# A change to a kernel

A Trainium2 kernel in Tile. Each change is traced through the code before it is run; then its result is given, and at the end why.

## The inputs

From the reference program:

~~~python
D_MODEL = 1024
BATCH = 1
SEQ = 256
DEPTH = 2
N_EVEN = (DEPTH + 1) // 2
N_ODD = DEPTH // 2
N_Q_HEADS = 8
N_KV_HEADS = 2
HEAD_DIM = 64
Q_GROUP = N_Q_HEADS // N_KV_HEADS
WINDOW = 128
ATTN_BLOCK = 128
ALIBI_MAX = 8.0
CONV_WIDTH_B = D_MODEL // 2
CONV_GROUPS_B = 8
CONV_K_B = 3
Q_DIM = N_Q_HEADS * HEAD_DIM
KV_DIM = N_KV_HEADS * HEAD_DIM
EVEN_IN = Q_DIM + 2 * KV_DIM + 3 * CONV_WIDTH_B
EVEN_MIX = Q_DIM + CONV_WIDTH_B
EVEN_SPLITS = (Q_DIM, Q_DIM + KV_DIM, Q_DIM + 2 * KV_DIM, Q_DIM + 2 * KV_DIM + CONV_WIDTH_B, Q_DIM + 2 * KV_DIM + 2 * CONV_WIDTH_B)
LRU_WIDTH = D_MODEL
LRU_HEADS = 8
LRU_HEAD_DIM = LRU_WIDTH // LRU_HEADS
CONV_K_C = 4
LRU_C = 8.0
D_FF = (D_MODEL * 7) // 2
N_EXPERTS = 8
TOP_K = 2
MOE_BLOCK = 128
NORM_EPS = 1e-6
NEG_INF = -1e30
kernel_name = 'hybrid_swa_shortconv_rglru_moe'
~~~

The reference program's inputs, by name, type and shape:

~~~text
x: float32 [1, 256, 1024]
norm_mix: float32 [2, 1024]
norm_ffn: float32 [2, 1024]
hy_w_in: float32 [1, 1024, 2304]
hy_q_gain: float32 [1, 64]
hy_k_gain: float32 [1, 64]
hy_sinks: float32 [1, 8]
hy_conv_w: float32 [1, 3, 512]
hy_w_out: float32 [1, 1024, 1024]
rg_w_in: float32 [1, 1024, 2048]
rg_conv_w: float32 [1, 4, 1024]
rg_conv_b: float32 [1, 1024]
rg_gate_a_w: float32 [1, 8, 128, 128]
rg_gate_a_b: float32 [1, 1024]
rg_gate_x_w: float32 [1, 8, 128, 128]
rg_gate_x_b: float32 [1, 1024]
rg_lambda: float32 [1, 1024]
rg_w_out: float32 [1, 1024, 1024]
ffn_w_gate: float32 [1, 1024, 3584]
ffn_w_up: float32 [1, 1024, 3584]
ffn_w_down: float32 [1, 3584, 1024]
moe_router: float32 [1, 1024, 8]
moe_w_gate: float32 [1, 8, 1024, 3584]
moe_w_up: float32 [1, 8, 1024, 3584]
moe_w_down: float32 [1, 8, 3584, 1024]
~~~

## The kernel

This version passes the check below. Lines that stand in the diff are not repeated here, as marked.

~~~python
from contextlib import ExitStack
import numpy as np
import concourse.bass as bass
import concourse.tile as tile
from concourse import mybir
from concourse.masks import make_identity
F32 = mybir.dt.float32
F32R = mybir.dt.float32r
I32 = mybir.dt.int32
U32 = mybir.dt.uint32
AF = mybir.ActivationFunctionType
OP = mybir.AluOpType
AX = mybir.AxisListType
PSUM = bass.MemoryType.PSUM
P = 128
S = 256
D = 1024
KC = D // P
DFF = 3584
NF = DFF // 512
NE = 8
# ... lines 22 to 66 stand in the diff
for _k, _c in CHUNKS:
    OFF[_k] = (_o, _c)
    _o += _c * P
NW = _o
def body(ctx, tc, x_d, w_d, prm_d, bv_d, rt_d, out_d):
# ... lines 72 to 84 stand in the diff
        return f"{s}_{uid[0]}"
    def b8(dt=F32R):
        return t8.tile([P, 2048], dt, tag="b8", name=nm("b8"))
    def b4(dt=F32):
# ... lines 89 to 124 stand in the diff
        T.matmul(o, a[0], b[1], start=False, stop=False)
        T.matmul(o, a[1], b[0], start=False, stop=last)
    def rsqrt(ss, n, inv):
        v, y, z = s16(), s16(), s16()
        v, y, z = v[:, :n], y[:, :n], z[:, :n]
        V.tensor_scalar(v, ss, inv, EPS, OP.mult, OP.add)
        V.tensor_scalar(y.bitcast(I32), v.bitcast(I32), 1, None, OP.logical_shift_right)
        V.tensor_scalar(y.bitcast(I32), y.bitcast(I32), -1, 0x5F3759DF, OP.mult, OP.add)
        V.tensor_scalar(v, v, -0.5, None, OP.mult)
        for _ in range(3):
            V.tensor_mul(z, y, y)
# ... lines 136 to 199 stand in the diff
    G.affine_select(dm, dm, pattern=[[1, S]], compare_op=OP.is_ge, fill=1e33, base=-1, channel_multiplier=-1)
    qg = cst.tile([P, HD], F32, name="qg")
# ... lines 202 to 257 stand in the diff
                T.matmul(pp[i % 2][:, (i // 2) * nk:(i // 2 + 1) * nk], qT[o:o + HD, h // 2, ts_],
                         kT[o:o + HD, kv, 0:nk], start=True, stop=True)
            for i in range(4):
                V.scalar_tensor_tensor(sc[:, i, :], dm[:, S - nk:S], -(2.0 ** -(g0 + i + 1)),
                                       pp[i % 2][:, (i // 2) * nk:(i // 2 + 1) * nk], OP.mult, OP.add)
            mx, den, es = s16(), s16(), s16()
            mx, den, es = mx[:, 0:4], den[:, 0:4], es[:, 0:4]
            V.tensor_reduce(mx, sc, AX.X, OP.max)
            V.tensor_tensor(mx, mx, sink[:, g0:g0 + 4], OP.max)
            V.tensor_sub(es, sink[:, g0:g0 + 4], mx)
            V.tensor_scalar(mx, mx, -1.0, None, OP.mult)
            A.activation(es, es, AF.Exp)
            for h in range(4):
                A.activation(sc[:, h, :], sc[:, h, :], AF.Exp, bias=mx[:, h:h + 1], accum_out=den[:, h:h + 1])
# ... lines 272 to 342 stand in the diff
    V.reciprocal(z8, z8)
    V.tensor_mul(z8, z8, u8)
    V.tensor_mul(y8, z8, z8)
    V.memset(q8, 2.0 / 19)
    for k in range(17, 0, -2):
        V.tensor_mul(q8, q8, y8)
        V.tensor_scalar(q8, q8, 2.0 / k, None, OP.add)
    V.tensor_mul(q8, q8, z8)
    V.tensor_scalar(z8, lam, -1.0, 0.0, OP.mult, OP.max)
# ... lines 352 to 369 stand in the diff
            V.tensor_scalar(xc[:, h, :], xb[:, h, :], col("cwr", n * 4 + 3), col("cb", n), OP.mult, OP.add)
            for k in (2, 1, 0):
                V.scalar_tensor_tensor(xc[:, h, 3 - k:S], xb[:, h, 0:S - 3 + k], col("cwr", n * 4 + k),
# ... lines 373 to 383 stand in the diff
                mm3(q, (gh[:, c], gl[:, c]), (xh[:, hh], xl[:, hh]), True, True)
                A.activation(o[:, hh], q, AF.Sigmoid, bias=col(bk, 4 * i + h))
        for h in range(4):
            hh = slice(h * S, (h + 1) * S)
            V.tensor_scalar(r[:, hh], r[:, hh], nsp[:, 4 * i + h:4 * i + h + 1], None, OP.mult)
        av, th = b4(), b4()
        A.activation(av, r, AF.Exp)
        A.activation(th, r, AF.Tanh)
        V.tensor_mul(r, av, av)
# ... lines 393 to 399 stand in the diff
        for h in range(4):
# ... lines 401 to 471 stand in the diff
        if base:
            rk = sm.tile([P, 2, NE], F32, tag="rk", name=nm("rk"))
            V.tensor_scalar(rk, rank, -float(base), None, OP.add)
# ... lines 475 to 489 stand in the diff
                    if on_act:
# ... lines 491 to 543 stand in the diff
                A.activation(sg, pg, AF.Sigmoid)
                V.tensor_mul(sg, pg, sg)
                V.tensor_mul(sg, pu, sg)
# ... lines 547 to 566 stand in the diff
    with tc.If(most > P):
        experts(P)
        store()
def _lay_out(i):
    f32 = np.float32
# ... lines 572 to 603 stand in the diff
    def cols(k, a):
# ... lines 605 to 621 stand in the diff
    arrays = _lay_out(inputs)
# ... lines 623 to 631 stand in the diff
~~~

## The check

Each version is built for the chip and then run in the instruction-level simulator with its race detector on. The run must end, and the outputs must be finite and agree with the reference within bounds. A version can fail by a data race, a semaphore race, a deadlock, NaN or inf, wrong values, a read of memory that it has not written, or a refusal by the build. The simulator fills memory that was never written with NaN and refuses most reads of bytes that still belong to an earlier tile. Tile gives a tile its slot at its first write; tiles of one tag take their slots in the order in which the code first writes them, while other ready work may be reordered; a deadlock over slots is found when the kernel is built.

## Change 1, to the kernel above

~~~diff
--- before.py
+++ after.py
@@ -22,45 +22,38 @@
 NH = 8
 HD = 64
 EPS = 1e-6
+N_RING = 8
+N_HL = 5
+PRIO = 150
 PRM = {}
 _n = 0
-for _k, _c in (("cwb", 12), ("cwr", 32), ("cb", 8), ("gab", 8), ("gxb", 8), ("lam", 8)):
+for _k, _c in (("nm0", 8), ("nf0", 8), ("nm1", 8), ("nf1", 8), ("cwb", 12), ("cwr", 32), ("cb", 8),
+               ("gab", 8), ("gxb", 8), ("lam", 8)):
     PRM[_k] = _n
     _n += _c
 NPRM = _n
-BV = {"nm0": 0, "nf0": 1024, "nm1": 2048, "nf1": 3072, "qg": 4096, "kg": 4160, "sink": 4224}
-NBV = 4232
+NBV = 2 * HD + NH
 def _chunks():
-    c = []
-    for i in range(2):
-        c.append((f"qkv{i}", 3072))
+    c = [(f"qkv{i}", 1536) for i in range(4)]
     for i in range(4):
-        c.append((f"cub{i}", 3072))
-    for i in range(2):
-        c.append((f"wo{i}", 4096))
+        c += [(f"cu{i}", 2048), (f"b{i}", 1024)]
+    c += [(f"wo{i}", 2048) for i in (2, 3, 0, 1)]
     for f in range(NF):
-        c.append((f"fg{f}", 4096))
-        c.append((f"fu{f}", 4096))
+        for i in range(2):
+            c += [(f"fg{f}_{i}", 2048), (f"fu{f}_{i}", 2048)]
         if f:
-            c.append((f"fd{f - 1}", 4096))
-    c.append((f"fd{NF - 1}", 4096))
-    for i in range(2):
-        c.append((f"rx{i}", 4096))
-    c.append(("rg", 2048))
-    for i in range(2):
-        c.append((f"ry{i}", 4096))
-    for i in range(2):
-        c.append((f"ro{i}", 4096))
-    prev = None
+            c += [(f"fd{f - 1}_{i}", 2048) for i in range(2)]
+    c += [(f"fd{NF - 1}_{i}", 2048) for i in range(2)]
+    c += [("rx0", 2048), ("rx1", 2048), ("rg", 2048), ("rx2", 2048), ("rx3", 2048)]
+    c += [(f"ry{i}", 2048) for i in range(4)]
+    c += [(f"ro{i}", 2048) for i in range(4)]
+    prev = []
     for e in range(NE):
         for f in range(NF):
-            c.append((f"mg{e}_{f}", 4096))
-            c.append((f"mu{e}_{f}", 4096))
-            if prev:
-                c.append(prev)
-            prev = (f"md{e}_{f}", 4096)
-    c.append(prev)
-    return c
+            c += [(f"m{m}{e}_{f}_{i}", 2048) for m in "gu" for i in range(2)]
+            c += prev
+            prev = [(f"md{e}_{f}_{i}", 2048) for i in range(2)]
+    return c + prev
 CHUNKS = _chunks()
 OFF = {}
 _o = 0
@@ -72,13 +65,13 @@
     nc = tc.nc
     V, A, T, G = nc.vector, nc.scalar, nc.tensor, nc.gpsimd
     cst = ctx.enter_context(tc.tile_pool(name="cst", bufs=1))
-    ring = ctx.enter_context(tc.tile_pool(name="ring", bufs=4))
-    hl = ctx.enter_context(tc.tile_pool(name="hl", bufs=3))
+    ring = ctx.enter_context(tc.tile_pool(name="ring", bufs=N_RING))
+    hl = ctx.enter_context(tc.tile_pool(name="hl", bufs=N_HL))
     t8 = ctx.enter_context(tc.tile_pool(name="t8", bufs=4))
     t4 = ctx.enter_context(tc.tile_pool(name="t4", bufs=8))
     t2 = ctx.enter_context(tc.tile_pool(name="t2", bufs=6))
-    sm = ctx.enter_context(tc.tile_pool(name="sm", bufs=4))
-    psp = ctx.enter_context(tc.tile_pool(name="psp", bufs=2, space=PSUM))
+    sm = ctx.enter_context(tc.tile_pool(name="sm", bufs=12))
+    psp = ctx.enter_context(tc.tile_pool(name="psp", bufs=8, space=PSUM))
     uid = [0]
     def nm(s):
         uid[0] += 1
@@ -89,36 +82,40 @@
         return t4.tile([P, 1024], dt, tag="b4", name=nm("b4"))
     def b2(dt=F32):
         return t2.tile([P, 512], dt, tag="b2", name=nm("b2"))
-    def s16(n=16, dt=F32):
-        return sm.tile([P, n], dt, tag=f"s{n}", name=nm("s"))
-    def ps(tag):
-        return psp.tile([P, 512], F32, tag=tag, name=nm("ps" + tag))
-    x_sb = cst.tile([P, 2, D], F32, name="x_sb")
-    for t in range(2):
-        nc.sync.dma_start(x_sb[:, t, :], x_d[t * P:(t + 1) * P, :])
+    def b1(dt=F32):
+        return t2.tile([P, S], dt, tag="b1", name=nm("b1"), bufs=6)
+    def s16():
+        return sm.tile([P, 16], F32, tag="s16", name=nm("s"))
+    def ps():
+        return psp.tile([P, 512], F32, tag="ps", name=nm("ps"))
+    def k3(ap, k=KC):
+        return ap.rearrange("p (k s) -> p k s", k=k)
+    x_sb = cst.tile([P, KC, S], F32, name="x_sb")
     prm = cst.tile([P, NPRM], F32, name="prm")
+    small = cst.tile([P, NBV], F32, name="small")
+    rt = cst.tile([P, KC * NE], F32, name="rt")
     nc.scalar.dma_start(prm, prm_d)
-    small = cst.tile([P, NBV - 4096], F32, name="small")
-    nc.scalar.dma_start(small, bv_d[0:1, 4096:NBV].partition_broadcast(P))
-    rt = cst.tile([P, KC * NE], F32, name="rt")
+    for i in range(4):
+        nc.sync.dma_start(x_sb[:, 2 * i:2 * i + 2, :], x_d[:, i * 512:(i + 1) * 512].rearrange("p (k s) -> p k s", k=2))
+    nc.scalar.dma_start(small, bv_d[0:1, :].partition_broadcast(P))
+    nc.scalar.dma_start(rt, rt_d)
     def col(k, i):
         return prm[:, PRM[k] + i:PRM[k] + i + 1]
     ident = cst.tile([P, P], F32, name="ident")
     make_identity(nc, ident)
-    def load_gain(k):
-        g = b4()
-        nc.scalar.dma_start(g, bv_d[0:1, BV[k]:BV[k] + D].partition_broadcast(P))
-        return g
+    ones = cst.tile([P, P], F32, name="ones")
+    G.memset(ones, 1.0)
     def load(k):
         o, n = OFF[k]
-        w = ring.tile([P, 4096], F32, tag="w", name=nm("w"))
+        w = ring.tile([P, 2048], F32, tag="w", name=nm("w"))
         nc.sync.dma_start(w[:, :n], w_d[o:o + n * P].rearrange("(p n) -> p n", p=P))
         return w
-    def split(src, n):
-        h = hl.tile([P, 2048], F32R, tag="H", name=nm("H"))
-        l = hl.tile([P, 2048], F32R, tag="L", name=nm("L"))
-        A.activation(h[:, :n], src, AF.Copy)
-        V.tensor_sub(l[:, :n], src, h[:, :n].bitcast(F32))
+    def split(src, n=1024):
+        h = hl.tile([P, 1024], F32R, tag="H", name=nm("H"))
+        l = hl.tile([P, 1024], F32R, tag="L", name=nm("L"))
+        with tc.high_priority(offset=PRIO):
+            A.activation(h[:, :n], src, AF.Copy)
+            V.tensor_sub(l[:, :n], src, h[:, :n].bitcast(F32))
         return h, l
     def mm3(o, a, b, first, last):
         T.matmul(o, a[0], b[0], start=first, stop=False)
@@ -136,64 +133,81 @@
             V.tensor_mul(z, z, v)
             V.scalar_tensor_tensor(y, z, 1.5, y, OP.add, OP.mult)
         return y
-    def norm(t, g):
-        sq, ss = b4(), s16()
-        A.activation(sq, x_sb[:, t, :], AF.Square, accum_out=ss[:, 0:1])
-        r = rsqrt(ss[:, 0:1], 1, 1.0 / D)
-        h = b4()
-        V.scalar_tensor_tensor(h, x_sb[:, t, :], r[:, 0:1], g, OP.mult, OP.mult)
-        return h
     def hl_of(src, oh, ol):
         A.activation(oh, src, AF.Copy)
         V.tensor_sub(ol, src, oh.bitcast(F32))
-    def norm_T(g):
+    def scaled(gk):
         th, tl = b8(), b8()
-        th3 = th.rearrange("p (k s) -> p k s", k=KC)
-        tl3 = tl.rearrange("p (k s) -> p k s", k=KC)
+        th, tl = k3(th), k3(tl)
+        for k in range(KC):
+            A.activation(th[:, k, :], x_sb[:, k, :], AF.Copy, scale=col(gk, k))
+            V.scalar_tensor_tensor(tl[:, k, :], x_sb[:, k, :], col(gk, k), th[:, k, :].bitcast(F32),
+                                   OP.mult, OP.subtract)
+        return th, tl
+    def norm_factor(spread=True):
+        tot = b1(F32)
+        for k in range(KC):
+            if k == 0:
+                A.activation(tot, x_sb[:, k, :], AF.Square)
+            else:
+                sq = b1(F32)
+                A.activation(sq, x_sb[:, k, :], AF.Square)
+                G.tensor_add(tot, tot, sq)
+        p = ps()
         for t in range(2):
-            h = norm(t, g)
-            for i in range(2):
-                p = ps("a")
-                for k in range(4):
-                    T.transpose(p[:, k * P:(k + 1) * P], h[:, (4 * i + k) * P:(4 * i + k + 1) * P], ident)
-                hl_of(p.rearrange("p (k s) -> p k s", k=4),
-                      th3[:, 4 * i:4 * i + 4, t * P:(t + 1) * P], tl3[:, 4 * i:4 * i + 4, t * P:(t + 1) * P])
-        return th3, tl3
+            T.matmul(p[:, t:t + 1], tot[:, t * P:(t + 1) * P], ones[:, 0:1], start=True, stop=True)
+        r = cst.tile([P, 2], F32, name=nm("r"))
+        y = rsqrt(p[:, 0:2], 2, 1.0 / D)
+        V.tensor_copy(r, y)
+        if not spread:
+            return r, None
+        dg = b1(F32)
+        p = ps()
+        for t in range(2):
+            V.tensor_scalar(dg[:, t * P:(t + 1) * P], ident, y[:, t:t + 1], None, OP.mult)
+            T.matmul(p[:, t * P:(t + 1) * P], ones, dg[:, t * P:(t + 1) * P], start=True, stop=True)
+        rs = b1(F32)
+        A.activation(rs, p[:, 0:S], AF.Copy)
+        return r, rs
+    def two(rs):
+        return rs[:, None, :].to_broadcast([P, 2, S])
     def tok(a, k, t):
         return a[0][:, k, t * P:(t + 1) * P], a[1][:, k, t * P:(t + 1) * P]
-    def accs():
-        return [[ps("y"), ps("y")], [ps("t"), ps("t")]]
-    def down(k, m, k0, acc, first, last, nk=4):
-        w = load(k)
-        pc = [split(w[:, i * 2048:(i + 1) * 2048], 2048) for i in range(2)]
-        def one(t, i):
-            h, l = pc[i // 2]
-            for c in range(2):
-                o = (i % 2) * 1024 + c * 512
-                mm3(acc[t][c], tok(m, k0 + i, t), (h[:, o:o + 512], l[:, o:o + 512]),
-                    first and i == 0, last and i == nk - 1)
+    def down(keys, m, ks, acc, first, last):
+        pc = []
+        for key in keys:
+            w = load(key)
+            for i in range(2):
+                pc.append(split(w[:, i * 1024:(i + 1) * 1024]))
+        def one(i, d):
+            h, l = pc[i]
+            c = slice(d * P, (d + 1) * P)
+            f = first and i == 0
+            z = last and i == len(pc) - 1
+            o = acc[d // 2][:, (d % 2) * S:(d % 2 + 1) * S]
+            T.matmul(o, h[:, c], m[0][:, ks[i], :], start=f and d % 2 == 0, stop=False, skip_group_check=True)
+            T.matmul(o, h[:, c], m[1][:, ks[i], :], start=False, stop=False, skip_group_check=True)
+            T.matmul(o, l[:, c], m[0][:, ks[i], :], start=False, stop=z and d % 2 == 1, skip_group_check=True)
         if last:
-            for t in range(2):
-                for i in range(nk):
-                    one(t, i)
+            for d in range(KC):
+                for i in range(len(pc)):
+                    one(i, d)
+                if d % 2:
+                    v = x_sb[:, d - 1:d + 1, :]
+                    V.tensor_add(v, k3(acc[d // 2], 2), v)
         else:
-            for i in range(nk):
-                for t in range(2):
-                    one(t, i)
-    def add_x(acc):
-        for t in range(2):
-            for c in range(2):
-                v = x_sb[:, t, c * 512:(c + 1) * 512]
-                V.tensor_add(v, acc[t][c], v)
+            for i in range(len(pc)):
+                for d in range(KC):
+                    one(i, d)
     def wide(src, hT, o, n):
-        h, l = split(src, KC * n)
         for j in range(n // P):
+            h, l = split(src[:, j * 1024:(j + 1) * 1024])
             for k in range(KC):
-                c = slice(k * n + j * P, k * n + (j + 1) * P)
+                c = slice(k * P, (k + 1) * P)
                 mm3(o[:, j * S:(j + 1) * S], (h[:, c], l[:, c]), (hT[0][:, k, :], hT[1][:, k, :]),
                     k == 0, k == KC - 1)
-    g = load_gain("nm0")
-    hT = norm_T(g)
+    hT = scaled("nm0")
+    rtok, rs = norm_factor()
     dm = cst.tile([P, S], F32, name="dm")
     G.iota(dm, pattern=[[-1, S]], base=P, channel_multiplier=1, allow_small_or_imprecise_dtypes=True)
     G.affine_select(dm, dm, pattern=[[-1, S]], compare_op=OP.is_ge, fill=1e33, base=P, channel_multiplier=1)
@@ -202,56 +216,55 @@
     V.tensor_scalar(qg, small[:, 0:HD], HD ** -0.5, None, OP.mult)
     kg = small[:, HD:2 * HD]
     sink = small[:, 2 * HD:2 * HD + NH]
-    acc = accs()
-    for c in range(2):
+    acc = [[ps(), ps()], [ps(), ps()]]
+    for c in range(4):
         w = load(f"qkv{c}")
-        for i in range(2):
-            h, l = split(w[:, i * 1536:(i + 1) * 1536], 1536)
-            for j in range(2):
-                k = c * 4 + i * 2 + j
-                for t in range(2):
-                    for q, (a, n) in enumerate(((0, 512), (512, 256))):
-                        s_ = slice(j * 768 + a, j * 768 + a + n)
-                        mm3(acc[t][q][:, :n], tok(hT, k, t), (h[:, s_], l[:, s_]), k == 0, k == KC - 1)
-    qT = b4().rearrange("p (j s) -> p j s", j=4)
-    kT = b2().rearrange("p (j s) -> p j s", j=2)
+        for j in range(2):
+            k = 2 * c + j
+            h, l = split(w[:, j * 768:(j + 1) * 768], 768)
+            for t in range(2):
+                for q, (a, n) in enumerate(((0, 512), (512, 256))):
+                    mm3(acc[t][q][:, :n], tok(hT, k, t), (h[:, a:a + n], l[:, a:a + n]), k == 0, k == KC - 1)
+    qT = k3(b4(), 4)
+    kT = k3(b2(), 2)
     vs = b2().rearrange("p (t d) -> p t d", t=4)
     mixH, mixL = b8(), b8()
-    mix = (mixH.rearrange("p (k s) -> p k s", k=KC), mixL.rearrange("p (k s) -> p k s", k=KC))
+    mix = (k3(mixH), k3(mixL))
     for t in range(2):
         ts_ = slice(t * P, (t + 1) * P)
         qp, kp = acc[t][0], acc[t][1]
+        rt1 = rtok[:, t:t + 1]
+        qn = b4()
+        A.activation(qn[:, 0:512], qp, AF.Copy, scale=rt1)
+        A.activation(qn[:, 512:640], kp[:, 0:128], AF.Copy, scale=rt1)
+        A.activation(vs[:, t, :], kp[:, 128:256], AF.Copy, scale=rt1)
         sq, ss = b4(), s16()
-        A.activation(sq[:, 0:512], qp, AF.Square)
-        A.activation(sq[:, 512:640], kp[:, 0:128], AF.Square)
+        A.activation(sq[:, 0:640], qn[:, 0:640], AF.Square)
         V.tensor_reduce(ss[:, 0:10], sq[:, 0:640].rearrange("p (h d) -> p h d", d=HD), AX.X, OP.add)
         r = rsqrt(ss[:, 0:10], 10, 1.0 / HD)
-        qn = b4()
         q3 = qn[:, 0:512].rearrange("p (h d) -> p h d", d=HD)
-        V.tensor_mul(q3, qp.rearrange("p (h d) -> p h d", d=HD), r[:, 0:8, None].to_broadcast([P, 8, HD]))
+        V.tensor_mul(q3, q3, r[:, 0:8, None].to_broadcast([P, 8, HD]))
         V.tensor_mul(q3, q3, qg[:, None, :].to_broadcast([P, 8, HD]))
-        k3 = qn[:, 512:640].rearrange("p (h d) -> p h d", d=HD)
-        V.tensor_mul(k3, kp[:, 0:128].rearrange("p (h d) -> p h d", d=HD),
-                     r[:, 8:10, None].to_broadcast([P, 2, HD]))
+        kn3 = qn[:, 512:640].rearrange("p (h d) -> p h d", d=HD)
+        V.tensor_mul(kn3, kn3, r[:, 8:10, None].to_broadcast([P, 2, HD]))
         kd = qn[:, 640:896].rearrange("p (h u d) -> p h u d", u=2, d=HD)
         for u in range(2):
-            V.tensor_mul(kd[:, :, u, :], k3, kg[:, None, :].to_broadcast([P, 2, HD]))
-        A.activation(vs[:, t, :], kp[:, 128:256], AF.Copy)
-        p = ps("a")
+            V.tensor_mul(kd[:, :, u, :], kn3, kg[:, None, :].to_broadcast([P, 2, HD]))
+        p = ps()
         for j in range(4):
             T.transpose(p[:, j * P:(j + 1) * P], qn[:, j * P:(j + 1) * P], ident)
-        V.tensor_copy(qT[:, :, ts_], p.rearrange("p (j s) -> p j s", j=4))
-        p = ps("a")
+        A.activation(qT[:, :, ts_], k3(p, 4), AF.Copy)
+        p = ps()
         for j in range(2):
             T.transpose(p[:, j * P:(j + 1) * P], qn[:, 640 + j * P:640 + (j + 1) * P], ident)
-        V.tensor_copy(kT[:, :, ts_], p[:, 0:256].rearrange("p (j s) -> p j s", j=2))
+        A.activation(kT[:, :, ts_], k3(p[:, 0:256], 2), AF.Copy)
         nk = P * (t + 1)
         per = 512 // nk
-        pv = ps("y")
+        pv = ps()
         for kv in range(2):
             g0 = kv * 4
-            sc = b4()[:, 0:4 * nk].rearrange("p (h s) -> p h s", h=4)
-            pp = [ps("a"), ps("a")]
+            sc = k3(b4()[:, 0:4 * nk], 4)
+            pp = [ps(), ps()]
             for i in range(4):
                 h = g0 + i
                 o = (h % 2) * HD
@@ -272,71 +285,70 @@
             V.tensor_add(den, den, es)
             V.reciprocal(den, den)
             for h0 in range(0, 4, per):
-                p = ps("t")
+                p = ps()
                 pT = b2()
                 for i in range(per):
                     h = h0 + i
                     V.tensor_scalar(sc[:, h, :], sc[:, h, :], den[:, h:h + 1], None, OP.mult)
                     for b in range(t + 1):
                         T.transpose(p[:, i * nk + b * P:i * nk + (b + 1) * P], sc[:, h, b * P:(b + 1) * P], ident)
-                V.tensor_copy(pT, p)
+                A.activation(pT, p, AF.Copy)
                 for i in range(per):
                     h = g0 + h0 + i
                     o = (h % 2) * HD
                     for b in range(t + 1):
                         T.matmul(pv[o:o + HD, (h // 2) * P:(h // 2 + 1) * P], vs[:, b, kv * HD:(kv + 1) * HD],
                                  pT[:, i * nk + b * P:i * nk + (b + 1) * P], start=b == 0, stop=b == t)
-        hl_of(pv.rearrange("p (k s) -> p k s", k=4), mix[0][:, 0:4, ts_], mix[1][:, 0:4, ts_])
+        hl_of(k3(pv, 4), mix[0][:, 0:4, ts_], mix[1][:, 0:4, ts_])
     for i in range(4):
-        w = load(f"cub{i}")
-        p1, p2 = ps("b"), ps("b")
-        for j, o in enumerate((p1[:, 0:S], p1[:, S:2 * S], p2[:, 0:S])):
-            wide(w[:, j * 1024:(j + 1) * 1024], hT, o, P)
-        c_sb = b2()
+        p1, p2 = ps(), ps()
+        wide(load(f"cu{i}"), hT, p1, S)
+        wide(load(f"b{i}"), hT, p2, P)
         cu = b2()
-        cv = b2()
-        A.activation(c_sb[:, 0:S], p1[:, 0:S], AF.Copy)
-        V.tensor_mul(cu[:, 0:S], p1[:, S:2 * S], c_sb[:, 0:S])
-        V.tensor_scalar(cv[:, 0:S], cu[:, 0:S], col("cwb", i * 3 + 2), None, OP.mult)
+        with tc.high_priority(offset=PRIO):
+            V.tensor_mul(k3(cu, 2), k3(p1, 2), two(rs))
+        bb = b1(F32)
+        with tc.high_priority(offset=PRIO):
+            V.tensor_mul(bb, p2[:, 0:S], rs)
+        c_, u_ = cu[:, 0:S], cu[:, S:2 * S]
+        V.tensor_mul(u_, c_, u_)
+        V.tensor_scalar(c_, u_, col("cwb", i * 3 + 2), None, OP.mult)
         for k in (1, 0):
-            V.scalar_tensor_tensor(cv[:, 2 - k:S], cu[:, 0:S - 2 + k], col("cwb", i * 3 + k), cv[:, 2 - k:S],
+            V.scalar_tensor_tensor(c_[:, 2 - k:S], u_[:, 0:S - 2 + k], col("cwb", i * 3 + k), c_[:, 2 - k:S],
                                    OP.mult, OP.add)
-        V.tensor_mul(cv[:, 0:S], p2[:, 0:S], cv[:, 0:S])
-        hl_of(cv[:, 0:S], mix[0][:, 4 + i, :], mix[1][:, 4 + i, :])
-    acc = accs()
-    for i in range(2):
-        down(f"wo{i}", mix, 4 * i, acc, i == 0, i == 1)
-    add_x(acc)
-    g = load_gain("nf0")
-    hT = norm_T(g)
-    acc = accs()
+        V.tensor_mul(c_, bb, c_)
+        hl_of(c_, mix[0][:, 4 + i, :], mix[1][:, 4 + i, :])
+    acc = [ps() for _ in range(4)]
+    down(["wo2", "wo3"], mix, [4, 5, 6, 7], acc, True, False)
+    down(["wo0", "wo1"], mix, [0, 1, 2, 3], acc, False, True)
+    hT = scaled("nf0")
+    _, rs = norm_factor()
+    acc = [ps() for _ in range(4)]
     prev = None
     for f in range(NF + 1):
         cur = None
         if f < NF:
-            wg, wu = load(f"fg{f}"), load(f"fu{f}")
             fh, fl = b4(F32R), b4(F32R)
             for i in range(2):
-                pg, pu = ps("a"), ps("b")
-                wide(wg[:, i * 2048:(i + 1) * 2048], hT, pg, S)
-                wide(wu[:, i * 2048:(i + 1) * 2048], hT, pu, S)
-                sg = b2()
-                A.activation(sg, pg, AF.Sigmoid)
-                V.tensor_mul(sg, pg, sg)
+                pg, pu = ps(), ps()
+                wide(load(f"fg{f}_{i}"), hT, pg, S)
+                wide(load(f"fu{f}_{i}"), hT, pu, S)
+                sg, gg = b2(), b2()
+                V.tensor_mul(k3(gg, 2), k3(pg, 2), two(rs))
+                A.activation(sg, gg, AF.Sigmoid)
+                V.tensor_mul(k3(gg, 2), k3(gg, 2), two(rs))
+                V.tensor_mul(sg, gg, sg)
                 V.tensor_mul(sg, pu, sg)
                 hl_of(sg, fh[:, i * 512:(i + 1) * 512], fl[:, i * 512:(i + 1) * 512])
-            cur = (fh.rearrange("p (k s) -> p k s", k=4), fl.rearrange("p (k s) -> p k s", k=4))
+            cur = (k3(fh, 4), k3(fl, 4))
         if prev:
-            down(f"fd{f - 1}", prev, 0, acc, f == 1, f == NF)
+            down([f"fd{f - 1}_{i}" for i in range(2)], prev, range(4), acc, f == 1, f == NF)
         prev = cur
-    add_x(acc)
-    g = load_gain("nm1")
-    hT = norm_T(g)
-    nc.scalar.dma_start(rt, rt_d)
+    hT = scaled("nm1")
+    _, rs = norm_factor()
     nsp = cst.tile([P, 8], F32, name="nsp")
-    u, z, z2, acc_s = s16(), s16(), s16(), s16()
     lam = prm[:, PRM["lam"]:PRM["lam"] + 8]
-    u8, z8, y8, q8 = u[:, 0:8], z[:, 0:8], z2[:, 0:8], acc_s[:, 0:8]
+    u8, z8, y8, q8 = (s16()[:, 0:8] for _ in range(4))
     V.scalar_tensor_tensor(u8, lam, -1.0, lam, OP.mult, OP.min)
     A.activation(u8, u8, AF.Exp)
     V.tensor_scalar(z8, u8, 2.0, None, OP.add)
@@ -352,18 +364,18 @@
     V.tensor_add(q8, q8, z8)
     V.tensor_scalar(nsp, q8, -8.0, None, OP.mult)
     mixH, mixL = b8(), b8()
-    mix = (mixH.rearrange("p (k s) -> p k s", k=KC), mixL.rearrange("p (k s) -> p k s", k=KC))
+    mix = (k3(mixH), k3(mixL))
     hs = []
     for i in range(2):
-        w = load(f"rx{i}")
-        xb = b4().rearrange("p (k s) -> p k s", k=4)
+        xb = k3(b4(), 4)
         for j in range(2):
-            p = ps("a")
-            wide(w[:, j * 2048:(j + 1) * 2048], hT, p, S)
-            A.activation(xb[:, 2 * j:2 * j + 2, :], p.rearrange("p (k s) -> p k s", k=2), AF.Copy)
+            p = ps()
+            wide(load(f"rx{2 * i + j}"), hT, p, S)
+            with tc.high_priority(offset=PRIO):
+                V.tensor_mul(xb[:, 2 * j:2 * j + 2, :], k3(p, 2), two(rs))
         if i == 0:
             wgt = load("rg")
-        xc = b4().rearrange("p (k s) -> p k s", k=4)
+        xc = k3(b4(), 4)
         xh, xl = b4(F32R), b4(F32R)
         for h in range(4):
             n = 4 * i + h
@@ -373,11 +385,11 @@
                                        xc[:, h, 3 - k:S], OP.mult, OP.add)
         hl_of(xc.rearrange("p k s -> p (k s)"), xh, xl)
         r, iv = b4(), b4()
-        gh, gl = split(wgt[:, i * 1024:(i + 1) * 1024], 1024)
+        gh, gl = split(wgt[:, i * 1024:(i + 1) * 1024])
         for j, (o, bk) in enumerate(((r, "gab"), (iv, "gxb"))):
             for h in range(4):
                 if h % 2 == 0:
-                    p = ps("b")
+                    p = ps()
                 c = slice(j * 512 + h * P, j * 512 + (h + 1) * P)
                 hh = slice(h * S, (h + 1) * S)
                 q = p[:, (h % 2) * S:(h % 2 + 1) * S]
@@ -393,7 +405,7 @@
         V.scalar_tensor_tensor(th, r, 1.0, th, OP.add, OP.mult)
         V.tensor_scalar(th, th, -1.0, 0.0, OP.mult, OP.max)
         A.activation(th, th, AF.Sqrt)
-        V.memset(th.rearrange("p (k s) -> p k s", k=4)[:, :, 0:1], 1.0)
+        V.memset(k3(th, 4)[:, :, 0:1], 1.0)
         V.tensor_mul(iv, iv, xc.rearrange("p k s -> p (k s)"))
         V.tensor_mul(iv, iv, th)
         hv = b4()
@@ -401,71 +413,81 @@
             hh = slice(h * S, (h + 1) * S)
             V.tensor_tensor_scan(hv[:, hh], av[:, hh], iv[:, hh], 0.0, OP.mult, OP.add)
         hs.append(hv)
-    for i in range(2):
-        w = load(f"ry{i}")
-        for j in range(2):
-            p = ps("a")
-            wide(w[:, j * 2048:(j + 1) * 2048], hT, p, S)
-            yg = b2()
-            A.activation(yg, p, AF.Gelu_apprx_tanh)
-            V.tensor_mul(yg, yg, hs[i][:, j * 512:(j + 1) * 512])
-            k0 = 4 * i + 2 * j
-            hl_of(yg.rearrange("p (k s) -> p k s", k=2), mix[0][:, k0:k0 + 2, :], mix[1][:, k0:k0 + 2, :])
-    acc = accs()
-    for i in range(2):
-        down(f"ro{i}", mix, 4 * i, acc, i == 0, i == 1)
-    add_x(acc)
-    g = load_gain("nf1")
+    for i in range(4):
+        p = ps()
+        wide(load(f"ry{i}"), hT, p, S)
+        yg = b2()
+        with tc.high_priority(offset=PRIO):
+            V.tensor_mul(k3(yg, 2), k3(p, 2), two(rs))
+        A.activation(yg, yg, AF.Gelu_apprx_tanh)
+        V.tensor_mul(yg, yg, hs[i // 2][:, (i % 2) * 512:(i % 2 + 1) * 512])
+        hl_of(k3(yg, 2), mix[0][:, 2 * i:2 * i + 2, :], mix[1][:, 2 * i:2 * i + 2, :])
+    acc = [ps() for _ in range(4)]
+    down(["ro0", "ro1"], mix, [0, 1, 2, 3], acc, True, False)
+    down(["ro2", "ro3"], mix, [4, 5, 6, 7], acc, False, True)
     iota8 = cst.tile([P, 8], F32, name="iota8")
     G.iota(iota8, pattern=[[1, 8]], base=0, channel_multiplier=0, allow_small_or_imprecise_dtypes=True)
     iota = cst.tile([P, P], F32, name="iota")
     G.iota(iota, pattern=[[1, P]], base=0, channel_multiplier=0, allow_small_or_imprecise_dtypes=True)
-    ones = cst.tile([P, P], F32, name="ones")
-    G.memset(ones, 1.0)
     tri = cst.tile([P, P], F32, name="tri")
     G.affine_select(tri, ones, pattern=[[1, P]], compare_op=OP.is_gt, fill=0.0, base=0, channel_multiplier=-1)
-    xh, xl = b8(), b8()
-    xh3, xl3 = xh.rearrange("p (t d) -> p t d", t=2), xl.rearrange("p (t d) -> p t d", t=2)
+    hx = k3(b8(F32))
+    for k in range(KC):
+        V.tensor_scalar(hx[:, k, :], x_sb[:, k, :], col("nf1", k), None, OP.mult)
+    rtok, _ = norm_factor(spread=False)
     gate = cst.tile([P, 2, NE], F32, name="gate")
     mask = cst.tile([P, 2, NE], F32, name="mask")
     rank = cst.tile([P, 2, NE], F32, name="rank")
+    p = ps()
     for t in range(2):
-        h = norm(t, g)
-        hTf = b4().rearrange("p (k s) -> p k s", k=KC)
-        for i in range(2):
-            p = ps("a")
-            for k in range(4):
-                T.transpose(p[:, k * P:(k + 1) * P], h[:, (4 * i + k) * P:(4 * i + k + 1) * P], ident)
-            A.activation(hTf[:, 4 * i:4 * i + 4, :], p.rearrange("p (k s) -> p k s", k=4), AF.Copy)
-        p = ps("b")
         for k in range(KC):
-            T.matmul(p[:, 0:NE], hTf[:, k, :], rt[:, k * NE:(k + 1) * NE], start=k == 0, stop=k == KC - 1)
-        hl_of(h, xh3[:, t, :], xl3[:, t, :])
-        lg, m8, ix, ixf, gg = s16(8), s16(8), sm.tile([P, 8], U32, tag="ix", name=nm("ix")), s16(8), s16(8)
-        V.tensor_copy(lg, p[:, 0:NE])
-        V.max(m8, lg)
-        V.max_index(ix, m8, lg)
-        V.tensor_copy(ixf, ix)
-        V.tensor_sub(gg[:, 0:1], m8[:, 0:1], m8[:, 1:2])
-        A.activation(gg[:, 2:3], gg[:, 0:1], AF.Sigmoid)
-        A.activation(gg[:, 3:4], gg[:, 0:1], AF.Sigmoid, scale=-1.0)
-        o1, o2 = s16(8), s16(8)
-        V.tensor_scalar(o1, iota8, ixf[:, 0:1], None, OP.is_equal)
-        V.tensor_scalar(o2, iota8, ixf[:, 1:2], None, OP.is_equal)
-        V.tensor_add(mask[:, t, :], o1, o2)
-        V.tensor_scalar(o1, o1, gg[:, 2:3], None, OP.mult)
-        V.scalar_tensor_tensor(gate[:, t, :], o2, gg[:, 3:4], o1, OP.mult, OP.add)
-    p = ps("b")
+            T.matmul(p[:, t * 8:(t + 1) * 8], hx[:, k, t * P:(t + 1) * P], rt[:, k * NE:(k + 1) * NE],
+                     start=k == 0, stop=k == KC - 1)
+    R2 = range(2)
+    rw = cst.tile([P, 2, 48], F32, name="rw")
+    lg, m8, ixf, gg, o1, o2 = ([rw[:, t, 8 * i:8 * i + 8] for t in R2] for i in range(6))
+    ix = [sm.tile([P, 8], U32, tag="ix", name=nm("ix")) for _ in R2]
+    for t in R2:
+        V.tensor_scalar(lg[t], p[:, t * 8:(t + 1) * 8], rtok[:, t:t + 1], None, OP.mult)
+    for t in R2:
+        V.max(m8[t], lg[t])
+    for t in R2:
+        V.max_index(ix[t], m8[t], lg[t])
+    for t in R2:
+        V.tensor_copy(ixf[t], ix[t])
+    for t in R2:
+        V.tensor_scalar(o1[t], iota8, ixf[t][:, 0:1], None, OP.is_equal)
+        V.tensor_scalar(o2[t], iota8, ixf[t][:, 1:2], None, OP.is_equal)
+    for t in R2:
+        V.tensor_add(mask[:, t, :], o1[t], o2[t])
+    p = ps()
     T.matmul(p[:, 0:8], tri, mask[:, 0, :], start=True, stop=True)
     T.matmul(p[:, 8:16], ones, mask[:, 0, :], start=True, stop=False)
     T.matmul(p[:, 8:16], tri, mask[:, 1, :], start=False, stop=True)
     T.matmul(p[:, 16:24], ones, mask[:, 0, :], start=True, stop=False)
     T.matmul(p[:, 16:24], ones, mask[:, 1, :], start=False, stop=True)
     V.tensor_copy(rank.rearrange("p t e -> p (t e)"), p[:, 0:16])
-    cm = s16(8)
+    cm = s16()[:, 0:8]
     cnt = cst.tile([P, 1], I32, name="cnt")
     V.max(cm, p[:, 16:24])
     V.tensor_copy(cnt, cm[:, 0:1])
+    for t in R2:
+        V.tensor_sub(gg[t][:, 0:1], m8[t][:, 0:1], m8[t][:, 1:2])
+        A.activation(gg[t][:, 2:3], gg[t][:, 0:1], AF.Sigmoid)
+        A.activation(gg[t][:, 3:4], gg[t][:, 0:1], AF.Sigmoid, scale=-1.0)
+        V.tensor_scalar(o1[t], o1[t], gg[t][:, 2:3], None, OP.mult)
+        V.scalar_tensor_tensor(gate[:, t, :], o2[t], gg[t][:, 3:4], o1[t], OP.mult, OP.add)
+    xh, xl = b8(), b8()
+    xh3, xl3 = xh.rearrange("p (t d) -> p t d", t=2), xl.rearrange("p (t d) -> p t d", t=2)
+    for t in R2:
+        for i in range(2):
+            p = ps()
+            for k in range(4):
+                T.transpose(p[:, k * P:(k + 1) * P], hx[:, 4 * i + k, t * P:(t + 1) * P], ident)
+            d = slice(i * 512, (i + 1) * 512)
+            A.activation(xh3[:, t, d], p, AF.Copy, scale=rtok[:, t:t + 1])
+            V.scalar_tensor_tensor(xl3[:, t, d], p, rtok[:, t:t + 1], xh3[:, t, d].bitcast(F32),
+                                   OP.mult, OP.subtract)
     def experts(base):
         sel = b8()
         sel4 = sel.rearrange("p (e t s) -> p e t s", e=NE, t=2)
@@ -475,15 +497,15 @@
         else:
             rk = rank
         def gather(e):
-            for t in range(2):
+            for t in R2:
                 V.tensor_scalar(sel4[:, e, t, :], iota, rk[:, t, e:e + 1], mask[:, t, e:e + 1],
                                 OP.is_equal, OP.mult)
             gh, gl = b4(F32R), b4(F32R)
-            for src, dst, on_act in ((xh3, gh, True), (xl3, gl, False)):
-                for i in range(2):
-                    p = ps("t")
+            for i in range(2):
+                for src, dst, on_act in ((xh3, gh, True), (xl3, gl, False)):
+                    p = ps()
                     for k in range(4):
-                        for t in range(2):
+                        for t in R2:
                             d = (4 * i + k) * P
                             T.matmul(p[:, k * P:(k + 1) * P], src[:, t, d:d + P], sel4[:, e, t, :],
                                      start=t == 0, stop=t == 1)
@@ -491,53 +513,63 @@
                         A.activation(dst[:, i * 512:(i + 1) * 512], p, AF.Copy)
                     else:
                         V.tensor_copy(dst[:, i * 512:(i + 1) * 512], p)
-            return gh.rearrange("p (k s) -> p k s", k=KC), gl.rearrange("p (k s) -> p k s", k=KC)
+            return k3(gh), k3(gl)
+        def back(e):
+            p = ps()
+            for t in R2:
+                T.transpose(p[:, t * P:(t + 1) * P], sel4[:, e, t, :].bitcast(F32), ident)
+            pt = b1(F32R)
+            A.activation(pt, p[:, 0:S], AF.Copy)
+            p = ps()
+            for t in R2:
+                T.matmul(p[:, 0:1], sel4[:, e, t, :].bitcast(F32), gate[:, t, e:e + 1], start=t == 0, stop=t == 1)
+            gs = s16()[:, 0:1]
+            V.tensor_copy(gs, p[:, 0:1])
+            return pt, gs
         def proj(k, xg, o):
-            w = load(k)
             for i in range(2):
-                h, l = split(w[:, i * 2048:(i + 1) * 2048], 2048)
-                for j in range(4):
-                    kc = 4 * i + j
-                    c = slice(j * 512, (j + 1) * 512)
-                    mm3(o, (xg[0][:, kc, :], xg[1][:, kc, :]), (h[:, c], l[:, c]), kc == 0, kc == KC - 1)
+                w = load(f"{k}_{i}")
+                for j in range(2):
+                    h, l = split(w[:, j * 1024:(j + 1) * 1024])
+                    for m in range(2):
+                        kc = 4 * i + 2 * j + m
+                        c = slice(m * 512, (m + 1) * 512)
+                        mm3(o, (xg[0][:, kc, :], xg[1][:, kc, :]), (h[:, c], l[:, c]), kc == 0, kc == KC - 1)
         def dproj(e, f, hd, y):
-            w = load(f"md{e}_{f}")
             for i in range(2):
-                h, l = split(w[:, i * 2048:(i + 1) * 2048], 2048)
+                w = load(f"md{e}_{f}_{i}")
                 for j in range(2):
+                    h, l = split(w[:, j * 1024:(j + 1) * 1024])
                     k = 2 * i + j
                     s_ = slice(k * P, (k + 1) * P)
                     for c in range(2):
-                        o = slice(j * 1024 + c * 512, j * 1024 + (c + 1) * 512)
+                        o = slice(c * 512, (c + 1) * 512)
                         mm3(y[c], (hd[0][:, s_], hd[1][:, s_]), (h[:, o], l[:, o]),
                             f == 0 and k == 0, f == NF - 1 and k == 3)
-        def combine(e, y):
-            p = ps("t")
-            for t in range(2):
-                T.transpose(p[:, t * P:(t + 1) * P], sel4[:, e, t, :].bitcast(F32), ident)
-            pt = t2.tile([P, 256], F32R, tag="pt", name=nm("pt"), bufs=2)
-            A.activation(pt, p[:, 0:256], AF.Copy)
+        def combine(y, pt, gs):
             yh, yl = b4(F32R), b4(F32R)
             for c in range(2):
-                hl_of(y[c], yh[:, c * 512:(c + 1) * 512], yl[:, c * 512:(c + 1) * 512])
-            for t in range(2):
-                for c in range(2):
-                    p = ps("t")
-                    T.matmul(p, pt[:, t * P:(t + 1) * P], yh[:, c * 512:(c + 1) * 512], start=True, stop=False)
-                    T.matmul(p, pt[:, t * P:(t + 1) * P], yl[:, c * 512:(c + 1) * 512], start=False, stop=True)
-                    v = x_sb[:, t, c * 512:(c + 1) * 512]
-                    V.scalar_tensor_tensor(v, p, gate[:, t, e:e + 1], v, OP.mult, OP.add)
+                d = slice(c * 512, (c + 1) * 512)
+                A.activation(yh[:, d], y[c], AF.Copy, scale=gs)
+                V.scalar_tensor_tensor(yl[:, d], y[c], gs, yh[:, d].bitcast(F32), OP.mult, OP.subtract)
+            for i in range(4):
+                p = ps()
+                for j in range(2):
+                    d = slice((2 * i + j) * P, (2 * i + j + 1) * P)
+                    T.matmul(p[:, j * S:(j + 1) * S], yh[:, d], pt, start=True, stop=False)
+                    T.matmul(p[:, j * S:(j + 1) * S], yl[:, d], pt, start=False, stop=True)
+                v = x_sb[:, 2 * i:2 * i + 2, :]
+                V.tensor_add(v, k3(p, 2), v)
         def finish(pv):
-            e, f, hd, y = pv
+            e, f, hd, y, bk = pv
             dproj(e, f, hd, y)
             if f == NF - 1:
-                combine(e, y)
-        prev = None
+                combine(y, *bk)
+        prev = nxt = None
         xg = gather(0)
-        y = None
         for e in range(NE):
             for f in range(NF):
-                pg, pu = ps("a"), ps("b")
+                pg, pu = ps(), ps()
                 proj(f"mg{e}_{f}", xg, pg)
                 proj(f"mu{e}_{f}", xg, pu)
                 sg = b2()
@@ -547,20 +579,23 @@
                 if prev:
                     finish(prev)
                 if f == 0:
-                    y = [ps("y"), ps("y")]
+                    y = [ps(), ps()]
+                if f == 2:
+                    bk = back(e)
                 if f == 4 and e + 1 < NE:
                     nxt = gather(e + 1)
-                p = ps("t")
+                p = ps()
                 for k in range(4):
                     T.transpose(p[:, k * P:(k + 1) * P], sg[:, k * P:(k + 1) * P], ident)
                 hh, hlo = b2(F32R), b2(F32R)
                 hl_of(p, hh, hlo)
-                prev = (e, f, (hh, hlo), y)
+                prev = (e, f, (hh, hlo), y, bk if f == NF - 1 else None)
             xg = nxt
         finish(prev)
     def store():
-        for t in range(2):
-            nc.sync.dma_start(out_d[t * P:(t + 1) * P, :], x_sb[:, t, :])
+        for i in range(4):
+            nc.sync.dma_start(out_d[:, i * 512:(i + 1) * 512].rearrange("p (k s) -> p k s", k=2),
+                              x_sb[:, 2 * i:2 * i + 2, :])
     experts(0)
     store()
     most = nc.values_load(cnt[0:1, 0:1], min_val=0, max_val=S)
@@ -572,32 +607,37 @@
     g = {k: np.asarray(v) for k, v in i.items()}
     def rows(w):
         return w.reshape(-1, P, w.shape[-1]).transpose(1, 0, 2)
-    def halves(w):
-        return w.reshape(KC, P, 2, 256).transpose(1, 2, 0, 3)
+    def columns(w):
+        return w.reshape(KC, P, -1, P).transpose(1, 2, 0, 3)
     w = np.empty(NW, f32)
     def put(k, a):
         o, n = OFF[k]
         w[o:o + n * P].reshape(P, n)[...] = np.ascontiguousarray(a).reshape(P, n)
     hy = g["hy_w_in"][0]
-    for c in range(2):
-        put(f"qkv{c}", rows(hy[c * 512:(c + 1) * 512, 0:768]))
-        put(f"wo{c}", rows(g["hy_w_out"][0][c * 512:(c + 1) * 512]))
-        put(f"ro{c}", rows(g["rg_w_out"][0][c * 512:(c + 1) * 512]))
-        put(f"ry{c}", halves(g["rg_w_in"][0][:, c * 512:(c + 1) * 512]))
-        put(f"rx{c}", halves(g["rg_w_in"][0][:, D + c * 512:D + (c + 1) * 512]))
+    for c in range(4):
+        s = slice(c * 256, (c + 1) * 256)
+        put(f"qkv{c}", rows(hy[s, 0:768]))
+        put(f"wo{c}", rows(g["hy_w_out"][0][s]))
+        put(f"ro{c}", rows(g["rg_w_out"][0][s]))
+        put(f"ry{c}", columns(g["rg_w_in"][0][:, 0:D][:, s]))
+        put(f"rx{c}", columns(g["rg_w_in"][0][:, D:2 * D][:, s]))
     gb, gc, gu = (hy[:, 768 + 512 * j:768 + 512 * (j + 1)] for j in range(3))
     for c in range(4):
         s = slice(c * P, (c + 1) * P)
-        put(f"cub{c}", np.stack([rows(m[:, s]) for m in (gc, gu, gb)], axis=1))
+        put(f"cu{c}", np.stack([rows(m[:, s]) for m in (gc, gu)], axis=1))
+        put(f"b{c}", rows(gb[:, s]))
     for f in range(NF):
-        s = slice(f * 512, (f + 1) * 512)
-        put(f"fg{f}", halves(g["ffn_w_gate"][0][:, s]))
-        put(f"fu{f}", halves(g["ffn_w_up"][0][:, s]))
-        put(f"fd{f}", rows(g["ffn_w_down"][0][s]))
-        for e in range(NE):
-            put(f"mg{e}_{f}", rows(g["moe_w_gate"][0, e][:, s]))
-            put(f"mu{e}_{f}", rows(g["moe_w_up"][0, e][:, s]))
-            put(f"md{e}_{f}", rows(g["moe_w_down"][0, e][s]))
+        for i in range(2):
+            s = slice(f * 512 + i * 256, f * 512 + (i + 1) * 256)
+            put(f"fg{f}_{i}", columns(g["ffn_w_gate"][0][:, s]))
+            put(f"fu{f}_{i}", columns(g["ffn_w_up"][0][:, s]))
+            put(f"fd{f}_{i}", rows(g["ffn_w_down"][0][s]))
+            c = slice(f * 512, (f + 1) * 512)
+            k = slice(i * 512, (i + 1) * 512)
+            for e in range(NE):
+                put(f"mg{e}_{f}_{i}", rows(g["moe_w_gate"][0, e][k, c]))
+                put(f"mu{e}_{f}_{i}", rows(g["moe_w_up"][0, e][k, c]))
+                put(f"md{e}_{f}_{i}", rows(g["moe_w_down"][0, e][s]))
     ga, gx = (g[k][0].transpose(1, 0, 2) for k in ("rg_gate_a_w", "rg_gate_x_w"))
     put("rg", np.stack([np.stack([m[:, 4 * c:4 * c + 4] for m in (ga, gx)], 1) for c in range(2)], 1))
     prm = np.empty((P, NPRM), f32)
@@ -605,17 +645,21 @@
         n = a.shape[0]
         m = a.reshape(n, -1, P).transpose(2, 1, 0).reshape(P, -1)
         prm[:, PRM[k]:PRM[k] + m.shape[1]] = m
+    for j in range(2):
+        cols(f"nm{j}", g["norm_mix"][j:j + 1])
+        cols(f"nf{j}", g["norm_ffn"][j:j + 1])
     cols("cwb", g["hy_conv_w"][0])
     cols("cwr", g["rg_conv_w"][0])
     cols("cb", g["rg_conv_b"])
     cols("gab", g["rg_gate_a_b"])
     cols("gxb", g["rg_gate_x_b"])
     cols("lam", g["rg_lambda"])
-    bv = np.concatenate([g["norm_mix"][0], g["norm_ffn"][0], g["norm_mix"][1], g["norm_ffn"][1],
-                         g["hy_q_gain"][0], g["hy_k_gain"][0], g["hy_sinks"][0]])[None]
+    bv = np.concatenate([g["hy_q_gain"][0], g["hy_k_gain"][0], g["hy_sinks"][0]])[None]
     rt = np.ascontiguousarray(rows(g["moe_router"][0])).reshape(P, KC * NE)
-    return {"x": np.ascontiguousarray(g["x"][0]), "w": w, "prm": prm,
-            "bv": np.ascontiguousarray(bv), "rt": rt}
+    x = np.ascontiguousarray(rows(g["x"][0].T)).reshape(P, KC * S)
+    return {"x": x, "w": w, "prm": prm, "bv": np.ascontiguousarray(bv), "rt": rt}
+def _out(o):
+    return np.ascontiguousarray(o.reshape(P, KC, S).transpose(2, 1, 0)).reshape(1, S, D)
 def kernel(**inputs):
     import concourse.bacc as bacc
     from concourse.bass_utils import run_bass_kernel_spmd
@@ -623,9 +667,9 @@
     nc = bacc.Bacc("TRN2", target_bir_lowering=False, num_devices=1)
     args = [nc.dram_tensor(f"in_{k}_dram", a.shape, mybir.dt.from_np(a.dtype), kind="ExternalInput").ap()
             for k, a in arrays.items()]
-    args.append(nc.dram_tensor("out_0_dram", (S, D), F32, kind="ExternalOutput").ap())
+    args.append(nc.dram_tensor("out_0_dram", (P, KC * S), F32, kind="ExternalOutput").ap())
     with tile.TileContext(nc) as tc:
         with ExitStack() as ctx:
             body(ctx, tc, *args)
     r = run_bass_kernel_spmd(nc, [{f"in_{k}_dram": a for k, a in arrays.items()}], core_ids=[0])
-    return r.results[0]["out_0_dram"].reshape(1, S, D)
+    return _out(r.results[0]["out_0_dram"])
~~~

### Trace

1. The hunks, in order.
- Constants: `N_RING = 8`, `N_HL = 5`, `PRIO`; norm gains move into `prm`; weight chunks shrink to at most 2048 columns.
- Pools: `ring` 8, `hl` 5, `sm` 12, `psp` one tag "ps" with 8 slots.
- Helpers: `b1` (6 slots), `x_sb` becomes [P, KC, S], `ones` moves up, `split` takes 1024 columns.
- Norm: `scaled`, `norm_factor`; `down` accumulates feature-major, two groups per bank.
- Attention: the factor `rtok` is applied at evacuation.
- Conv, FFN, recurrent block: the factor `rs` is applied to PSUM results.
- Router: `hx` (a `b8`), `rw`, then `xh`, `xl`.
- Experts: `back`, gated `combine`.
- Host: layouts of `x`, weights and output.

2. SBUF per partition. `ring` 8×8 KiB = 64 (before 4×16 = 64). `hl` 2×5×4 = 40 (before 2×3×8 = 48). `t8` 32, `t4` 32, `b2` 12, `b1` 6, with `pt` (2) gone. `cst` keeps `x_sb` 8, `dm` 1, four [P,P] tiles 2, small tiles about 2. The total is near 201 KiB, about 2 KiB below the passing version's.

3. Do the eight "ps" slots suffice in attention? `acc` holds 4. At t=0, `acc[0]` is released after the three `A.activation(..., scale=rt1)` reads. Then `acc[1]` (2), `pp` (2), `pv` (1) and a transpose `p` (1) make 6. In FFN and `down`, `acc` 4 plus `pg`, `pu` 2 leave two. In experts, `y` 2, `pg`, `pu` and transients stay below 8.

4. `t8`, 4 slots. Layer 0: `hT` 2 and `mix` 2. `scaled("nf0")` writes `th` once the old `hT` is released by the last conv `wide`; `tl` likewise. Router: the "nm1" `hT` is released after `ry3`, so `hx` gets a slot, and `mix` goes after `down(["ro2","ro3"])`. `hx`, `xh`, `xl`, `sel` make exactly 4. The second `experts(P)` needs `xh`, `xl` and one new `sel`, with `hx` released.

5. `hl` and `ring`. `down` holds four `H` and four `L` at once, against 5 slots each. One slot stays free for the next `split`. In `ring`, `wgt` is held over i=0 and i=1, one of eight.

6. `b1`, 6 slots. `norm_factor` writes `tot`, seven `sq` each released by its `G.tensor_add`, then `dg`, `rs`. `rs` stays live through its layer. The peak is `tot`, an old `rs`, and rotating `sq`. In experts `pt` lives from f=2 to the `combine` run at the next expert's f=0, so one or two are live.

7. `s16`, 12 slots. Attention holds `ss`, `v`, `y`, `z`, then `mx`, `den`, `es`. `gs` lives over five f trips, during which no other `s16()` is called unless `base`-related code does so; `rk` has its own tag.

8. `t4`, 8 slots. Attention: `qT`, `qn`, `sq`, `sc` give 4 to 5. Recurrent i=1: `hs[0]`, `xb`, `xc`, `xh`, `xl` make 5. `xb` is released after the conv, so `r`, `iv` give 6. `xh`, `xl` go after the gate matmuls, `av`, `th` give 6, and `hv` at most 7. `b2` in FFN: `sg`, `gg`. In experts: `sg`, `hh`, `hlo` of the previous trip and two new ones, 5 of 6.

9. Two groups per bank in `down`. With `first`, i=0: d=0 has `start=True` on `acc[0][:, 0:256]`. The Trainium skill, "PSUM — Partial Sum Buffer", states that a first matmul clears the written-bits of the whole bank, and that a matmul without it overwrites where the bit is clear. So d=1 with `start=False` on columns 256:512 overwrites, and its next two matmuls add. Columns are disjoint and M=128 covers all quadrants. No later `start=True` touches `acc`: `f = first and i == 0`, and in FFN `first` is `f == 1` only. Matmuls start and complete in program order, so d=0 precedes d=1.

10. Other shared banks. `wide` runs j=0 to completion before j=1's `start=True`, which clears bits and keeps data. `combine` does the same with j. The router runs t=0 over all k before t=1. In `back`, `p[:, 0:1]` is one group over t. Each is sequential, so no partial sum is lost.

11. Unwritten reads. `p2` is written on 0:256 and read as `p2[:, 0:S]`. `sq[:, 0:640]` reads `qn[:, 0:640]`, written by the two copies. `h[:, :768]` is read up to 512+256 = 768. `rsqrt(p[:, 0:2], ...)` reads the two columns written. `rw` fields: `gg[t]` columns 0, 2, 3 are written before use. `bk` is first read at f=6, after f=2; at f=0 the conditional yields `None` without evaluating `bk`. `store` reads all of `x_sb`.

12. Operand legality. Each vector op has at most one PSUM tensor input, for example `V.tensor_mul(k3(gg, 2), k3(pg, 2), two(rs))`. `G.tensor_add(tot, tot, sq)` is SBUF only. `A.activation(..., AF.Copy, scale=col(gk, k))` uses a pointer scale, which the Trainium skill, "ScalarE: Activation LUTs", allows for ACTIVATE; "per-set limits" aside, Copy is noted there as getting special operand handling by the back end, and what that handling refuses the skill does not say. The one-column fp32 matmuls `p[:, t:t + 1]` use plain F32 operands, not F32R. `skip_group_check` is a builder argument whose behaviour is not printed.

13. Values of the norm. `tot[p, s]` sums squares over k; the matmul with `ones[:, 0:1]` sums over p, giving one value per token on partitions. `ones.T @ dg` gives `rs[m, t*128+n] = y[n, t]`. FFN: `gg = pg*rs`, `sg = sigmoid(gg)`, `gg *= rs`, `sg = gg*sg*pu` equals silu(g)·(pu·rs). The sigmoid read of `gg` before the rewrite is a tracked dependency. Conv: c and u are both scaled, and `bb = p2*rs`.

14. Layouts. `qkv{c}` holds rows c·256 onward as [p, 2, 768], so `k = 2*c + j`. `columns` gives [p, j, k, 128], matching `src[:, j*1024:]` and `c = slice(k*P, ...)`. `wo2`, `wo3` hold rows 512–1023, matching `ks` 4–7; the load order 2, 3, 0, 1 is by key. `fd{f}_{i}` rows give `pc` index 2i+j over `range(4)`. `mg` [p, 4, 512]: piece j holds k=2j, 2j+1, so `kc = 4*i + 2*j + m`; i=1, j=1, m=1 gives 7. `md`: `k = 2*i + j`. `rx{2i+j}` fills heads 4i+2j, +1. `_out` maps [p,k,s] to [s, k·128+p].

15. Experts. `gs[slot] = Σ sel[tok, slot]·gate[tok, e]`, zero for empty slots. `pt` is [slot, 256 tokens]; `yh[:, d].T @ pt` gives [feature, token] for chunk 2i+j, added to `x_sb[:, 2i:2i+2, :]`. `hx`, `xh`, `xl` are formed before any `combine` rewrites `x_sb`, since `hx` reads it earlier in program order.

16. Weighing. No slot count exceeds its pool, no read precedes its write, and the indices agree. The open risks are builder refusals (step 12) and a slot cycle produced by reordering with `high_priority`. The riskiest new access is the second group in each `acc` bank, left without a start by `start=f and d % 2 == 0`. The forecast is a pass.

Verdict before the run: it passes the check (chance of passing: 66 in 100).

### Result

The version passed the check.

## Why change 1 passed

A near version deadlocked:

~~~text
DeadlockException: Deadlock detected!
Tile H_669_5203 (needed by I-5205, InstActivation from kernel.py::117) is waiting for a slot of tag 'H' of pool 'hl' (bufs=6); all of that tag's slots are held by H_654_5137, H_656_5147, H_659_5159, H_661_5169, H_664_5181, H_666_5191.
Tile s_633_5020 (needed by I-5034, InstTensorScalarPtr from kernel.py::459) is waiting for a slot of tag 's16' of pool 'sm' (bufs=6); all of that tag's slots are held by s_624_5011, s_625_5012, s_627_5014, s_630_5017, s_631_5018, s_632_5019.
[cut]
~~~

From that version to this one:

~~~diff
--- before.py
+++ after.py
@@ -24,5 +24,5 @@
 EPS = 1e-6
 N_RING = 8
-N_HL = 6
+N_HL = 5
 PRIO = 150
 PRM = {}
@@ -71,5 +71,5 @@
     t4 = ctx.enter_context(tc.tile_pool(name="t4", bufs=8))
     t2 = ctx.enter_context(tc.tile_pool(name="t2", bufs=6))
-    sm = ctx.enter_context(tc.tile_pool(name="sm", bufs=6))
+    sm = ctx.enter_context(tc.tile_pool(name="sm", bufs=12))
     psp = ctx.enter_context(tc.tile_pool(name="psp", bufs=8, space=PSUM))
     uid = [0]
@@ -445,5 +445,6 @@
                      start=k == 0, stop=k == KC - 1)
     R2 = range(2)
-    lg, m8, ixf, gg, o1, o2 = ([s16()[:, 0:8] for _ in R2] for _ in range(6))
+    rw = cst.tile([P, 2, 48], F32, name="rw")
+    lg, m8, ixf, gg, o1, o2 = ([rw[:, t, 8 * i:8 * i + 8] for t in R2] for i in range(6))
     ix = [sm.tile([P, 8], U32, tag="ix", name=nm("ix")) for _ in R2]
     for t in R2:
~~~

The tightest place is the router, where both token halves now run side by side (`for t in R2`). The rule has two halves: a tile is released only after all its accessors, so it keeps its slot until its last reader; and, as the check states, tiles of one tag are first written in code order.

In the near version the twelve temporaries were `s16()` tiles and `sm` had `bufs=6`. The message's line 459, counted from the diff's hunk at line 445, is the `o2[t]` line. By creation order, the waiting s_633_5020 is then `o2[1]`, and the six holders are `m8[0]`, `m8[1]`, `ixf[1]`, `o1[0]`, `o1[1]`, `o2[0]`. `ixf[1]` is read by the blocked `V.tensor_scalar(o2[t], iota8, ixf[t][:, 1:2], None, OP.is_equal)` itself. The other five are last read in the gate loop, which needs `gg[0]`, a tile of the same tag written later. Seven slots are needed and six exist. The wait on tag 'H' is likely downstream, since the expert matmuls need `mask`; the diff takes a slot from that tag (`N_HL` 6 to 5), so more `H` slots are not what mended it.

The same loops stand in the passing version. There `rw = cst.tile([P, 2, 48], F32, name="rw")` holds all twelve temporaries (2 × 6 × 8 values) in one tile outside the tag, so these loops take no `s16` slot; after them the router takes only `cm`, and `back` later takes `gs`. `bufs=12` also exceeds seven. Either edit alone: not run. The pass is a simulator result and settles nothing about the chip.

The trace in hindsight. Steps 3 to 8, the slot counts, decided it, but step 7 skipped the router. Step 11 checked `rw` only for unwritten reads and missed that it keeps twelve temporaries out of tag "s16". Step 16 ranked the `acc` banks as riskiest; the near version failed on slots.

Step 12 is false in "Copy is noted there": the special handling of Copy is stated in the Trainium skill, "ScalarE activation tables: per-element evaluation and per-set limits".

Step 12 (`skip_group_check`) rested on a builder argument whose behaviour is not printed. Step 7's reserve ("unless `base`-related code") was not needed: the `if base:` lines are printed and take only `rk`, which has its own tag. The result settles, for build and simulator, the pointer scale on Copy, `skip_group_check` and the slot cycle under `high_priority`.

To carry over. When a change turns a per-tile loop into several loops over both tiles, list for each pool tag the temporaries live at each first write, counting the input of the writing instruction and tiles whose last read sits in a later loop, and compare the peak with `bufs`.
